# A change to a kernel

A Trainium2 kernel in Tile for eight cores. Each change is traced through the code before it is run; then its result is given, and at the end why.

## The inputs

From the reference program:

~~~python
D_MODEL = 1024
BATCH = 1
SEQ = 2048
DEPTH = 1
N_META = 16
D_MIX = D_MODEL
D_CONV = D_MIX // 2
CONV_WIDTH = 31
GLA_HEADS = 4
GLA_DV = (D_MIX - D_CONV) // GLA_HEADS
GLA_DK = GLA_DV // 2
GLA_GATE_RANK = 16
GLA_TAU = 16.0
CHUNK = 64
D_FF = 4 * D_MODEL
LN_EPS = 1e-5
DEEPNORM_ALPHA = (2.0 * DEPTH) ** 0.25
DEEPNORM_BETA = (8.0 * DEPTH) ** -0.25
SPLIT_SIZES = (D_CONV, D_CONV,
               GLA_HEADS * GLA_DK, GLA_HEADS * GLA_DK,
               GLA_HEADS * GLA_DV, GLA_HEADS * GLA_DV,
               GLA_GATE_RANK)
D_IN = sum(SPLIT_SIZES)
SPLIT_IDX = tuple(int(i) for i in np.cumsum(SPLIT_SIZES)[:-1])
kernel_name = "hymba_conformer_gla_deepnorm"
_first_inputs = setup_float32
_narrow_inputs = setup_float32
~~~

The reference program's inputs, by name, type and shape, before any split over the cores:

~~~text
x: bfloat16 [1, 2048, 1024]
meta_tokens: bfloat16 [16, 1024]
ln_in_g: bfloat16 [1024]
ln_in_b: bfloat16 [1024]
w_in: bfloat16 [1, 1024, 2576]
conv_w: bfloat16 [1, 31, 512]
conv_b: bfloat16 [1, 512]
conv_ln_g: bfloat16 [1, 512]
conv_ln_b: bfloat16 [1, 512]
gate_up: bfloat16 [1, 16, 256]
gate_bias: bfloat16 [1, 256]
gla_norm_g: bfloat16 [1, 128]
w_out: bfloat16 [1, 1024, 1024]
ln1_g: bfloat16 [1, 1024]
ln1_b: bfloat16 [1, 1024]
w_ff1: bfloat16 [1, 1024, 4096]
w_ff2: bfloat16 [1, 4096, 1024]
ln2_g: bfloat16 [1, 1024]
ln2_b: bfloat16 [1, 1024]
~~~

## The kernel

This version passes the check below.

~~~python
import numpy as np
import ml_dtypes
from concourse import mybir, bass
from concourse.libnrt import PhysicalAddress, get_dma_mask_from_physical, logical_to_physical_core_id
F32 = mybir.dt.float32
BF = mybir.dt.bfloat16
U16 = mybir.dt.uint16
AF = mybir.ActivationFunctionType
OP = mybir.AluOpType
ET = mybir.EngineType
ALPHA = 2.0 ** 0.25
EPS = 1e-5
GROUPS = [list(range(8))]
KT = 8
TOK = 256
HALO = 32
NT = TOK + HALO
def input_shard_spec():
    return {}
def _tables():
    ident = np.eye(128, dtype=np.float32)
    s = np.arange(128)[:, None]
    c = np.arange(128)[None, :]
    mask = ((s // 64 == c // 64) & (s <= c)).astype(np.float32)
    stack = (np.arange(128)[:, None] % 32 == np.arange(32)[None, :]).astype(np.float32)
    consts = np.concatenate([ident, mask, stack], axis=1).astype(ml_dtypes.bfloat16)
    percore = np.zeros((8, 30), np.float32)
    for r in range(8):
        percore[r, 0] = 1.0 if r == 0 else 0.0
        percore[r, 1] = 0.0 if r == 0 else 1.0
        for p in range(2):
            for j in range(7):
                percore[r, 2 + 7 * p + j] = 1.0 if j < r else 0.0
                percore[r, 16 + 7 * p + j] = 0.0 if j < r else 1.0
    selh = np.zeros((8, 48, 32), np.float32)
    for r in range(8):
        for i in range(16):
            selh[r, i, i] = 1.0
            selh[r, 32 + i if r == 0 else 16 + i, 16 + i] = 1.0
    return consts, percore, selh.reshape(384, 32).astype(ml_dtypes.bfloat16)
def kernel(tc, ins, outs):
    nc = tc.nc
    out = outs[0][0]
    consts_np, percore_np, selh_np = _tables()
    consts_d = nc.inline_tensor(consts_np, name="consts_tab")
    percore_d = nc.inline_tensor(percore_np, name="percore_tab")
    selh_d = nc.inline_tensor(selh_np, name="selh_tab")
    pid = nc.partition_id()
    x = ins["x"][0]
    w_in = ins["w_in"][0].rearrange("(k p) c -> p k c", p=128)
    w_out = ins["w_out"][0].rearrange("(k p) c -> p k c", p=128)
    w1 = ins["w_ff1"][0].rearrange("(k p) c -> p k c", p=128)
    w2 = ins["w_ff2"][0].rearrange("(f p) c -> p f c", p=128)
    from contextlib import ExitStack
    with ExitStack() as es:
        P = es.enter_context(tc.tile_pool(name="p", bufs=1))
        W = es.enter_context(tc.tile_pool(name="w", bufs=1))
        T = es.enter_context(tc.tile_pool(name="t", bufs=2))
        E_cm = tc.tile_pool(name="e", bufs=1)
        E = E_cm.__enter__()
        PS = es.enter_context(tc.tile_pool(name="ps", bufs=8, space=bass.MemoryType.PSUM))
        es.enter_context(tc.manual_schedule())
        def ps(shape, dt=F32):
            return PS.tile(shape, dt, tag="ps", name="ps")
        V, A, G, M = nc.vector, nc.scalar, nc.gpsimd, nc.tensor
        xt = [E.tile([128, 1024], BF, name=f"x{t}", tag=("vt", "yb")[t]) for t in range(2)]
        xh = E.tile([48, 1024], BF, name="xh", tag="xh_osq")
        consts = P.tile([128, 288], BF, name="consts")
        pc = P.tile([128, 30], F32, name="pc")
        vrow = E.tile([18, 128], BF, name="vrow")
        cw = E.tile([32, 512], BF, name="cw")
        gup = E.tile([128, 256], BF, name="gup")
        vrowb = E.tile([32, 128], BF, name="vrowb")
        warm = P.tile([128, 512], BF, name="warm")
        selh = E.tile([48, 32], BF, name="selh")
        nhalf = P.tile([128, 1], F32, name="nhalf")
        G.memset(nhalf[:], -0.5)
        row = lambda ap: ap.rearrange("(r f) -> r f", f=128)
        for t in range(2):
            for q, eng in ((0, nc.sync), (1, nc.scalar)):
                eng.dma_start(xt[t][:, q * 512:(q + 1) * 512], x[bass.ds(pid * TOK + t * 128, 128), q * 512:(q + 1) * 512])
        hoff = (pid * TOK + 2048 - 32) % 2048
        nc.sync.dma_start(xh[0:32, :], x[bass.ds(hoff, 32), :])
        nc.scalar.dma_start(consts[:], consts_d[:, :])
        nc.sync.dma_start(xh[32:48, :], ins["meta_tokens"][:, :])
        nc.scalar.dma_start(vrow[0:8, :], row(ins["ln_in_g"]))
        nc.sync.dma_start(vrow[8:16, :], row(ins["ln_in_b"]))
        G.dma_start(vrow[16:18, :], row(ins["gate_bias"][0]))
        G.dma_start(selh[:], selh_d[bass.ds(pid * 48, 48), :])
        G.dma_start(pc[:], percore_d[bass.ds(pid, 1), :].partition_broadcast(128))
        V.memset(cw[:], 0.0)
        G.dma_start(cw[0:31, :], ins["conv_w"][0])
        G.memset(warm[:], 1.0)
        V.memset(gup[:], 0.0)
        voff = {"ln_in_g": 0, "ln_in_b": 8, "gate_bias": 16, "conv_b": 18, "conv_ln_g": 22, "conv_ln_b": 26, "gla_norm_g": 30, "ln1_g": 31, "ln1_b": 39}
        nvec = 29
        wg = W.tile([128, 8, 32], BF, name="wg")
        V.memset(wg[:], 0.0)
        wk = W.tile([128, 8, 256], BF, name="wk")
        wv = W.tile([128, 8, 512], BF, name="wv", tag="w8", bufs=6)
        wcv = W.tile([128, 8, 512], BF, name="wcv", tag="w8", bufs=6)
        wcg = W.tile([128, 8, 512], BF, name="wcg", tag="w8", bufs=6)
        wq = W.tile([128, 8, 256], BF, name="wq")
        wr = W.tile([128, 8, 512], BF, name="wr", tag="w8", bufs=6)
        nc.sync.dma_start(wv[:, 0:4], w_in[:, 0:4, 1536:2048])
        nc.sync.dma_start(wv[:, 4:8], w_in[:, 4:8, 1536:2048])
        nc.sync.dma_start(wg[:, :, 0:16], w_in[:, :, 2560:2576])
        nc.sync.dma_start(wk[:], w_in[:, :, 1280:1536])
        nc.sync.dma_start(wcg[:], w_in[:, :, 512:1024])
        nc.sync.dma_start(vrowb[0:4, :], row(ins["conv_b"][0]))
        nc.sync.dma_start(wcv[:], w_in[:, :, 0:512])
        nc.sync.dma_start(vrowb[4:8, :], row(ins["conv_ln_g"][0]))
        nc.sync.dma_start(vrowb[8:12, :], row(ins["conv_ln_b"][0]))
        nc.sync.dma_start(vrowb[12:13, :], row(ins["gla_norm_g"][0]))
        nc.sync.dma_start(vrowb[13:21, :], row(ins["ln1_g"][0]))
        nc.sync.dma_start(vrowb[21:29, :], row(ins["ln1_b"][0]))
        nc.sync.dma_start(wq[:], w_in[:, :, 1024:1280])
        nc.sync.dma_start(wr[:], w_in[:, :, 2048:2560])
        wo = [W.tile([128, 4, 1024], BF, name=f"wo{i}", tag="w8", bufs=6) for i in range(2)]
        for i in range(2):
            nc.sync.dma_start(wo[i][:], w_out[:, 4 * i:4 * i + 4, :])
        ident = consts[:, 0:128]
        stack = consts[:, 256:288]
        amask = consts[:, 128:256].bitcast(U16)
        epst = P.tile([128, 1], F32, name="epst")
        A.activation(epst[:], nhalf[:], AF.Softplus)
        rst = E.tile([128, NT], F32, name="rst")
        V.memset(rst[:], 1.0)
        for c in (0, 16, 32, 96, 160, 224):
            V.memset(rst[:, c:c + 1], 0.0)
        AT = [E.tile([128, 4, 128], BF, name=f"AT{h}") for h in range(2)]
        for h in range(2):
            V.memset(AT[h][:], 0.0)
        ones1 = E.tile([128, 128], BF, name="ones1")
        V.memset(ones1[:], 1.0)
        onesc = E.tile([128, 128], BF, name="onesc")
        V.memset(onesc[:], 1.0 / 512)
        onese = E.tile([128, 32], BF, name="onese")
        G.memset(onese[:], 1.0 / 128)
        kdm4 = E.tile([128, 2, 4, 32], BF, name="kdm4")
        G.memset(kdm4[:], 0.0)
        gsc = E.tile([128, 2, 7], F32, name="gsc")
        G.memset(gsc[:], 0.0)
        gini = E.tile([128, 2, 7], F32, name="gini")
        G.memset(gini[:], 0.0)
        G.memset(gini[:, :, 0:1], 1.0)
        def rstd(ve, n, w=1):
            rs = T.tile([128, w], F32, name=f"rs{w}", bufs=4)
            G.tensor_tensor(out=rs[:n], in0=ve, in1=nhalf[:n].to_broadcast([n, w]), op=OP.pow)
            return rs
        def ln_stats(srcs, n):
            st = T.tile([128, 2, 6], F32, name="st", bufs=4)
            for i, s_ in enumerate(srcs):
                V.bn_stats(st[:n, i, :], s_)
            mv = T.tile([128, 2], F32, name="mv", bufs=4)
            V.bn_aggr(mv[:n], st[:n])
            ve = T.tile([128, 1], F32, name="ve", bufs=4)
            V.tensor_scalar(out=ve[:n], in0=mv[:n, 1:2], scalar1=EPS, scalar2=None, op0=OP.add)
            return mv, rstd(ve[:n], n)
        pwarm = ps([128, 512])
        for _ in range(5):
            M.matmul(pwarm[:], lhsT=warm[:, 0:128], rhs=warm[:], start=True, stop=True)
        sT = E.tile([128, 8, NT], BF, name="sT")
        xn = [E.tile([128, 1024], BF, name=f"xn{t}", tag=f"xn{t}") for t in range(2)]
        xnh = E.tile([48, 1024], BF, name="xnh", tag="xnh_co")
        vec = P.tile([128, 48], F32, name="vec")
        ngb = P.tile([128, 2], F32, name="ngb")
        def vcol(n, i):
            return vec[:, voff[n] + i:voff[n] + i + 1]
        hsum = T.tile([48, 1], F32, name="hsum")
        hmu = T.tile([48, 1], F32, name="hmu")
        hsq = T.tile([48, 1], F32, name="hsq")
        A.activation(xnh[:], xh[:], AF.Copy, accum_out=hsum[:])
        A.activation(hmu[:], hsum[:], AF.Copy, scale=-1.0 / 1024)
        mv0, rs0 = ln_stats([xt[0][:, 0:512], xt[0][:, 512:1024]], 128)
        nb0 = T.tile([128, 1], F32, name="nb")
        st1 = T.tile([128, 2, 6], F32, name="st", bufs=4)
        V.bn_stats(st1[:, 0, :], xt[1][:, 0:512])
        V.tensor_scalar(out=nb0[:], in0=mv0[:, 0:1], scalar1=rs0[:], scalar2=-1.0, op0=OP.mult, op1=OP.mult)
        V.tensor_scalar(out=xn[0][:, 0:512], in0=xt[0][:, 0:512], scalar1=mv0[:, 0:1], scalar2=rs0[:], op0=OP.subtract, op1=OP.mult)
        A.activation(xn[0][:, 512:1024], xt[0][:, 512:1024], AF.Identity, bias=nb0[:], scale=rs0[:])
        V.bn_stats(st1[:, 1, :], xt[1][:, 512:1024])
        A.activation(xnh[:], xh[:], AF.Square, bias=hmu[:], accum_out=hsq[:])
        mv1 = T.tile([128, 2], F32, name="mv", bufs=4)
        V.bn_aggr(mv1[:], st1[:])
        ve1 = T.tile([128, 1], F32, name="ve", bufs=4)
        V.tensor_scalar(out=ve1[:], in0=mv1[:, 1:2], scalar1=EPS, scalar2=None, op0=OP.add)
        rs1 = rstd(ve1[:], 128)
        pv = ps([128, 18], BF)
        M.transpose(pv[:], vrow[:], ident[:18, :18])
        V.tensor_copy(vec[:, 0:18], pv[:])
        V.tensor_scalar(out=ngb[:], in0=vec[:, 16:18], scalar1=-1.0, scalar2=None, op0=OP.mult)
        V.tensor_scalar(out=xn[1][:], in0=xt[1][:], scalar1=mv1[:, 0:1], scalar2=rs1[:], op0=OP.subtract, op1=OP.mult)
        hve = T.tile([48, 1], F32, name="hve")
        V.tensor_scalar(out=hve[:], in0=hsq[:], scalar1=1.0 / 1024, scalar2=EPS, op0=OP.mult, op1=OP.add)
        rsh = rstd(hve[:], 48)
        cwr = E.tile([32, 16, 4, 32], BF, name="cwr", tag="cwr")
        for g in range(4):
            G.dma_start(gup[32 * g:32 * g + 16, :], ins["gate_up"][0])
        G.tensor_copy(cwr[:], cw[:].rearrange("q (g c) -> q g c", c=32).unsqueeze(2).to_broadcast([32, 16, 4, 32]))
        def tr_mm(xsrc):
            pts = []
            for q4 in range(2):
                pt = ps([128, 4, 128], BF)
                pts.append(pt)
                for j in range(4):
                    k = 4 * q4 + j
                    M.transpose(pt[:, j, :], xsrc[:, k * 128:(k + 1) * 128], ident)
            return pts
        def evac(pts, g, b, dstf):
            for j in range(4):
                A.activation(dstf(j), pts[0][:, j, :], AF.Identity, bias=vcol(b, j), scale=vcol(g, j))
                V.tensor_scalar(out=dstf(4 + j), in0=pts[1][:, j, :], scalar1=vcol(g, 4 + j), scalar2=vcol(b, 4 + j), op0=OP.mult, op1=OP.add)
        def tr_evac(xsrc, t, g, b, dstf):
            evac(tr_mm(xsrc), g, b, dstf)
        def keep_warm(n):
            for _ in range(n):
                M.matmul(pwarm[:], lhsT=warm[:, 0:128], rhs=warm[:], start=True, stop=True)
        vt = E.tile([128, 2, 512], BF, name="vt", tag="vt")
        vm = E.tile([128, 512], BF, name="vm")
        KO = (0, 4, 1, 5, 2, 6, 3, 7)
        def vproj(p_, t, ks):
            for i in ks:
                k = KO[i]
                M.matmul(p_[:], lhsT=sT[:, k, HALO + t * 128:HALO + (t + 1) * 128], rhs=wv[:, k, :], start=(i == 0), stop=(i == KT - 1))
        pts0 = tr_mm(xn[0])
        evac(pts0, "ln_in_g", "ln_in_b", lambda k: sT[:, k, HALO:HALO + 128])
        keep_warm(2)
        pv0 = ps([128, 512])
        pv1 = ps([128, 512])
        vproj(pv0, 0, range(0, 2))
        pts1 = tr_mm(xn[1])
        evac(pts1, "ln_in_g", "ln_in_b", lambda k: sT[:, k, HALO + 128:NT])
        V.tensor_scalar(out=xnh[:], in0=xh[:], scalar1=hmu[:], scalar2=rsh[:48], op0=OP.add, op1=OP.mult)
        vproj(pv0, 0, range(2, 8))
        vproj(pv1, 1, range(0, 4))
        pth = ps([128, 8, 32])
        for k in range(8):
            M.matmul(pth[:, k, :], lhsT=xnh[:, k * 128:(k + 1) * 128], rhs=selh[:], start=True, stop=True)
        vproj(pv1, 1, range(4, 8))
        hT = E.tile([128, 8, 32], BF, name="hT")
        V.tensor_tensor(out=hT[:], in0=pth[:], in1=vec[:, 0:8].unsqueeze(2).to_broadcast([128, 8, 32]), op=OP.mult)
        V.tensor_tensor(out=sT[:, :, 0:HALO], in0=hT[:], in1=vec[:, 8:16].unsqueeze(2).to_broadcast([128, 8, 32]), op=OP.add)
        A.activation(vt[:, 0, :], pv0[:], AF.Copy)
        sTa = E.tile([128, 8, TOK], BF, name="sTa")
        V.tensor_scalar(out=sTa[:], in0=sT[:, :, HALO:NT], scalar1=ALPHA, scalar2=None, op0=OP.mult)
        def proj(w, c0, m, lo, hi):
            p_ = ps([128, hi - lo])
            for k in range(KT):
                M.matmul(p_[:m, :], lhsT=w[:, k, c0:c0 + m], rhs=sT[:, k, lo:hi], start=(k == 0), stop=(k == KT - 1))
            return p_
        pg = ps([128, NT])
        for k in range(KT):
            g = k % 4
            M.matmul(pg[32 * g:32 * g + 32, :], lhsT=wg[:, k, :], rhs=sT[:, k, 0:NT], start=(k < 4), stop=(k >= 4), tile_position=(0, 32 * g))
        pwt = ps([128, 16, 32])
        for c in range(16):
            M.matmul(pwt[:, c, :], lhsT=cwr[:, c].rearrange("q j c -> q (j c)"), rhs=ident[:32, :32], start=True, stop=True)
        wt4 = E.tile([128, 16, 8], BF, name="wt4")
        for j in range(4):
            A.activation(wt4[32 * j:32 * j + 32], pwt[32 * j:32 * j + 32, :, j::4], AF.Copy)
        dg = E.tile([128, 16, 8, 32], BF, name="dg", tag="dg")
        for ct in range(4):
            G.tensor_tensor(out=dg[:, 4 * ct:4 * ct + 4], in0=wt4[:, 4 * ct:4 * ct + 4].unsqueeze(3).to_broadcast([128, 4, 8, 32]),
                            in1=stack.unsqueeze(1).unsqueeze(1).to_broadcast([128, 4, 8, 32]), op=OP.mult)
        gd = E.tile([128, NT], BF, name="gd")
        V.tensor_copy(gd[:], pg[:])
        A.activation(vt[:, 1, :], pv1[:], AF.Copy)
        pk = [proj(wk, 0, 128, 0, NT)]
        eb = E.tile([128, 2, NT], F32, name="eb")
        ke = E.tile([128, 2, NT], BF, name="ke")
        bcs = E.tile([128, 2, NT], F32, name="bcs")
        kd = E.tile([128, 2, TOK], BF, name="kd")
        sps = []
        for p in range(2):
            pz = ps([128, NT])
            M.matmul(pz[:], lhsT=gup[:, p * 128:(p + 1) * 128], rhs=gd[:], start=True, stop=True)
            sp = E.tile([128, NT], F32, name="sp", bufs=2)
            A.activation(sp[:], pz[:], AF.Softplus, bias=ngb[:, p:p + 1], scale=-1.0)
            sps.append(sp)
        A.activation(epst[:], nhalf[:], AF.Exp)
        pk.append(proj(wk, 128, 128, 0, NT))
        for p in range(2):
            V.tensor_tensor_scan(bcs[:, p, :], rst[:], sps[p][:], 0.0, OP.mult, OP.add)
        enb = [E.tile([128, NT], F32, name="enb", bufs=2) for _ in range(2)]
        for p in range(2):
            A.activation(enb[p][:], bcs[:, p, :], AF.Exp, scale=1.0 / 16)
            A.activation(eb[:, p, :], bcs[:, p, :], AF.Exp, scale=-1.0 / 16)
        for p in range(2):
            V.tensor_tensor(out=ke[:, p, :], in0=pk[p][:], in1=enb[p][:], op=OP.mult)
            for n in range(4):
                e = HALO + 64 * (n + 1)
                V.tensor_scalar(out=kd[:, p, 64 * n:64 * (n + 1)], in0=ke[:, p, e - 64:e], scalar1=eb[:, p, e - 1:e], scalar2=None, op0=OP.mult)
            V.tensor_scalar(out=kdm4[:, p, :, 16:32], in0=ke[:, p, 16:32].unsqueeze(1).to_broadcast([128, 4, 16]),
                            scalar1=eb[:, p, 31:32], scalar2=pc[:, 0:1], op0=OP.mult, op1=OP.mult)
        pvm = ps([128, 512])
        for k in range(KT):
            g = k % 4
            M.matmul(pvm[32 * g:32 * g + 32, :], lhsT=sT[:, k, 0:32], rhs=wv[:, k, :], start=(k < 4), stop=(k >= 4), tile_position=(0, 32 * g))
        A.activation(vm[:], pvm[:], AF.Copy)
        hc = E.tile([128, 4, NT + 2], BF, name="hc")
        V.memset(hc[:, :, NT:NT + 2], 0.0)
        def conv_in(ct):
            pgt = proj(wcg, ct * 128, 128, 0, NT)
            th = E.tile([128, NT], BF, name="th", bufs=2)
            A.activation(th[:], pgt[:], AF.Tanh, scale=0.5)
            pvl = proj(wcv, ct * 128, 128, 0, NT)
            tv = E.tile([128, NT], BF, name="tv", bufs=2)
            A.activation(tv[:], pvl[:], AF.Copy, scale=0.5)
            return th, tv
        def conv_gate(ct, thv):
            th, tv = thv
            V.scalar_tensor_tensor(out=hc[:, ct, 0:NT], in0=th[:], scalar=1.0, in1=tv[:], op0=OP.add, op1=OP.mult)
            V.tensor_scalar(out=hc[:, ct, 0:16], in0=hc[:, ct, 0:16], scalar1=pc[:, 1:2], scalar2=None, op0=OP.mult)
        kdt = E.tile([128, 2, 2, 128], BF, name="kdt")
        kdmt = E.tile([128, 2, 128], BF, name="kdmt")
        Pn = E.tile([128, 5, 2], F32, name="Pn")
        V.memset(Pn[:, 0, :], 1.0)
        thv0 = conv_in(0)
        ptk = ps([128, 2, 3, 128], BF)
        for p in range(2):
            for t in range(2):
                M.transpose(ptk[:, p, t, :], kd[:, p, t * 128:(t + 1) * 128], ident)
            M.transpose(ptk[:, p, 2, :], kdm4[:, p].rearrange("q a b -> q (a b)"), ident)
        V.tensor_copy(kdmt[:], ptk[:, :, 2, :])
        for p in range(2):
            V.tensor_copy(kdt[:, p], ptk[:, p, 0:2, :])
        conv_gate(0, thv0)
        thv1 = conv_in(1)
        dsm = ps([128, 2, 128])
        for p in range(2):
            for hh in range(2):
                h = 2 * p + hh
                M.matmul(dsm[64 * hh:64 * hh + 64, p, :], lhsT=kdmt[:, p, 64 * hh:64 * hh + 64], rhs=vm[:, h * 128:(h + 1) * 128], start=True, stop=True)
        dsp = [ps([128, 2, 2, 128]) for _ in range(2)]
        for t in range(2):
            for p in range(2):
                for hf in range(2):
                    for hh in range(2):
                        h = 2 * p + hh
                        M.matmul(dsp[hf][64 * hh:64 * hh + 64, t, p, :], lhsT=kdt[64 * hf:64 * hf + 64, p, t, 64 * hh:64 * hh + 64],
                                 rhs=vt[64 * hf:64 * hf + 64, t, h * 128:(h + 1) * 128], start=True, stop=True)
        for n in range(4):
            e = HALO + 64 * (n + 1)
            V.tensor_tensor(out=Pn[:, n + 1, :], in0=Pn[:, n, :], in1=eb[:, :, e - 1], op=OP.mult)
        Sl = E.tile([128, 4, 2, 128], F32, name="Sl")
        pay = E.tile([128, 260], U16, name="pay")
        allp = E.tile([128, 8, 260], U16, name="allp")
        V.tensor_copy(Sl[:, 0], dsm[:])
        conv_gate(1, thv1)
        for n in range(4):
            e = HALO + 64 * (n + 1)
            for p in range(2):
                dst = Sl[:, n + 1, p, :] if n < 3 else pay[:, p * 128:(p + 1) * 128].bitcast(BF)
                V.scalar_tensor_tensor(out=dst, in0=Sl[:, n, p, :], scalar=eb[:, p, e - 1:e], in1=dsp[n % 2][:, n // 2, p, :], op0=OP.mult, op1=OP.add)
        V.tensor_copy(pay[:, 256:260].bitcast(F32), Pn[:, 4, :])
        with tc.collective(replica_groups=GROUPS, shared_outs=[allp[:]], sems=1) as cc:
            inc = cc.remote_dma_broadcast_einops(allp[:], pay[:], remote_sem=cc.sems[0], repeat="R p f -> S p R f")
            cc.wait_inc(cc.sems[0], inc, acquire=[allp[:]])
        gate_d = P.tile([1, 8], U16, name="gate_d")
        nc.sync.dma_start(gate_d[:], allp[0:1, 0, 0:8])
        w1t = []
        for i in range(3):
            t_ = W.tile([128, 8, 1024], BF, name=f"w1_{i}", tag="w16", bufs=3)
            for q in range(2):
                nc.sync.dma_start(t_[:, 4 * q:4 * q + 4, :], w1[:, 4 * q:4 * q + 4, i * 1024:(i + 1) * 1024])
            w1t.append(t_)
        yb = E.tile([128, 4, TOK], BF, name="yb", tag="yb")
        NQ = 284
        def conv_rep(ct):
            hc4 = E.tile([128, 4, NQ], BF, name="hc4", bufs=4)
            for i in range(4):
                pb = ps([128, NQ])
                for j in range(4):
                    M.matmul(pb[32 * j:32 * j + 32, :], lhsT=ident[32 * i:32 * i + 32, 32 * i:32 * i + 32], rhs=hc[32 * i:32 * i + 32, ct, 2 + j:2 + j + NQ],
                             start=True, stop=True, tile_position=(32 * i, 32 * j))
                if i % 2:
                    A.activation(hc4[:, i, :], pb[:], AF.Copy)
                else:
                    V.tensor_copy(hc4[:, i, :], pb[:])
            return hc4
        def conv_mm(ct, hc4):
            py = ps([128, TOK])
            for m in range(8):
                for i in range(4):
                    M.matmul(py[32 * i:32 * i + 32, :], lhsT=dg[:, 4 * ct + i, m, :], rhs=hc4[:, i, 4 * m:4 * m + TOK], start=(m == 0), stop=(m == 7), tile_position=(0, 32 * i))
            A.activation(yb[:, ct, :], py[:], AF.Identity, bias=vcol("conv_b", ct))
        h4 = [None] * 4
        h4[0] = conv_rep(0)
        thv2 = conv_in(2)
        h4[1] = conv_rep(1)
        conv_gate(2, thv2)
        pvb = ps([128, 32], BF)
        M.transpose(pvb[:, :nvec], vrowb[:nvec, :], ident[:nvec, :nvec])
        V.tensor_copy(vec[:, 18:18 + nvec], pvb[:, :nvec])
        thv3 = conv_in(3)
        h4[2] = conv_rep(2)
        conv_gate(3, thv3)
        A.activation(epst[:], nhalf[:], AF.Silu)
        qe = E.tile([128, 2, TOK], BF, name="qe")
        def qproj(p):
            pq = proj(wq, p * 128, 128, HALO, NT)
            V.scalar_tensor_tensor(out=qe[:, p, :], in0=pq[:], scalar=0.125, in1=eb[:, p, HALO:NT], op0=OP.mult, op1=OP.mult)
        qproj(0)
        h4[3] = conv_rep(3)
        qproj(1)
        def scores(hh):
            pa = ps([128, 4, 128])
            for t in range(2):
                for p in range(2):
                    M.matmul(pa[:, 2 * t + p, :], lhsT=ke[64 * hh:64 * hh + 64, p, HALO + t * 128:HALO + (t + 1) * 128],
                             rhs=qe[64 * hh:64 * hh + 64, p, t * 128:(t + 1) * 128], start=True, stop=True)
            V.copy_predicated(AT[hh][:], amask.unsqueeze(1).to_broadcast([128, 4, 128]), pa[:])
        allD = allp[:, 0:7, 256:260].bitcast(F32).rearrange("q j p -> q p j")
        Dm = E.tile([128, 2, 7], F32, name="Dm")
        mj = pc[:, 2:16].rearrange("q (p j) -> q p j", p=2)
        V.tensor_tensor(out=Dm[:], in0=allD, in1=mj, op=OP.mult)
        V.tensor_tensor(out=Dm[:], in0=Dm[:], in1=pc[:, 16:30].rearrange("q (p j) -> q p j", p=2), op=OP.add)
        V.tensor_copy(gsc[:, :, 1:7], Dm[:, :, 6:0:-1])
        wj = E.tile([128, 2, 7], F32, name="wj")
        V.tensor_tensor_scan(wj[:].rearrange("q p j -> q (p j)"), gsc[:].rearrange("q p j -> q (p j)"), gini[:].rearrange("q p j -> q (p j)"), 0.0, OP.mult, OP.add)
        V.tensor_tensor(out=wj[:], in0=wj[:], in1=mj[:, :, ::-1], op=OP.mult)
        wdg = E.tile([128, 2, 7, 128], BF, name="wdg", tag="cwr")
        for j in range(7):
            V.tensor_scalar(out=wdg[:, 0, j, :], in0=ident, scalar1=wj[:, 0, 6 - j:7 - j], scalar2=None, op0=OP.mult)
            if j < 3:
                V.tensor_scalar(out=wdg[:, 1, j, :], in0=ident, scalar1=wj[:, 1, 6 - j:7 - j], scalar2=None, op0=OP.mult)
            else:
                A.activation(wdg[:, 1, j, :], ident, AF.Copy, scale=wj[:, 1, 6 - j:7 - j])
        conv_mm(0, h4[0])
        conv_mm(1, h4[1])
        conv_mm(2, h4[2])
        conv_mm(3, h4[3])
        qg = E.tile([128, 2, TOK], BF, name="qg")
        for p in range(2):
            G.tensor_tensor(out=qg[:, p].rearrange("q (n c) -> q n c", n=4), in0=qe[:, p].rearrange("q (n c) -> q n c", n=4),
                            in1=Pn[:, 0:4, p].unsqueeze(2).to_broadcast([128, 4, 64]), op=OP.mult)
        Slb = E.tile([128, 4, 2, 128], BF, name="Slb")
        G.tensor_copy(Slb[:], Sl[:])
        sr = E.tile([128, 4, TOK], BF, name="sr")
        def rproj(h):
            pr = proj(wr, h * 128, 128, HALO, NT)
            A.activation(sr[:, h, :], pr[:], AF.Silu)
        rproj(0)
        pmean = ps([128, TOK])
        for ct in range(4):
            M.matmul(pmean[:], lhsT=onesc[:], rhs=yb[:, ct, :], start=(ct == 0), stop=(ct == 3))
        yc = E.tile([128, 4, TOK], BF, name="yc", tag="xn0")
        ysq = E.tile([128, 4, TOK], BF, name="ysq", tag="xn1")
        for ct in range(4):
            V.tensor_tensor(out=yc[:, ct, :], in0=yb[:, ct, :], in1=pmean[:], op=OP.subtract)
            A.activation(ysq[:, ct, :], yc[:, ct, :], AF.Square)
        pS = ps([128, 2, 128])
        for p in range(2):
            for j in range(7):
                M.matmul(pS[:, p, :], lhsT=wdg[:, p, j, :], rhs=allp[:, j, p * 128:(p + 1) * 128].bitcast(BF), start=(j == 0), stop=(j == 6))
        Sinb = E.tile([128, 2, 128], BF, name="Sinb")
        A.activation(Sinb[:], pS[:], AF.Copy)
        scores(0)
        scores(1)
        rproj(1)
        pvr = ps([128, 2])
        for t in range(2):
            for ct in range(4):
                M.matmul(pvr[:, t:t + 1], lhsT=ysq[:, ct, t * 128:(t + 1) * 128], rhs=onesc[:, 0:1], start=(t == 0 and ct == 0), stop=(ct == 3), skip_group_check=True)
        crs = E.tile([128, 2], F32, name="crs")
        V.tensor_scalar(out=crs[:], in0=pvr[:], scalar1=EPS, scalar2=None, op0=OP.add)
        crp = rstd(crs[:], 128, 2)
        cdg = E.tile([128, 2, 128], BF, name="cdg")
        for t in range(2):
            V.tensor_scalar(out=cdg[:, t, :], in0=ident, scalar1=crp[:, t:t + 1], scalar2=None, op0=OP.mult)
        osq = E.tile([128, 2, 4, 128], BF, name="osq", tag="xh_osq")
        og = E.tile([128, 2, 4, 128], F32, name="og", tag="dg")
        go = E.tile([128, 2, 4, 128], BF, name="go")
        def attn_mm(t):
            po = [ps([128, 2, 128]) for _ in range(2)]
            for hh in range(2):
                for p in range(2):
                    M.matmul(po[hh][:, p, :], lhsT=vt[:, t, (2 * p + hh) * 128:(2 * p + hh + 1) * 128], rhs=AT[hh][:, 2 * t + p, :],
                             start=(p == 0), stop=False, skip_group_check=True)
            for c in range(2):
                n = 2 * t + c
                for p in range(2):
                    for hh in range(2):
                        M.matmul(po[hh][:, p, c * 64:(c + 1) * 64], lhsT=Slb[64 * hh:64 * hh + 64, n, p, :], rhs=qe[64 * hh:64 * hh + 64, p, n * 64:(n + 1) * 64],
                                 start=False, stop=False, skip_group_check=True)
            for p in range(2):
                for hh in range(2):
                    M.matmul(po[hh][:, p, :], lhsT=Sinb[64 * hh:64 * hh + 64, p, :], rhs=qg[64 * hh:64 * hh + 64, p, t * 128:(t + 1) * 128],
                             start=False, stop=True, skip_group_check=True)
            return po
        def attn_sq(t, po):
            for hh in range(2):
                A.activation(osq[:, t, 2 * hh:2 * hh + 2, :], po[hh][:], AF.Square)
        def attn_og(t, po):
            for hh in range(2):
                V.scalar_tensor_tensor(out=og[:, t, 2 * hh:2 * hh + 2, :], in0=po[hh][:], scalar=vcol("gla_norm_g", 0),
                                       in1=sr[:].rearrange("q (p h) c -> q h p c", h=2)[:, hh, :, t * 128:(t + 1) * 128], op0=OP.mult, op1=OP.mult)
        def rms_mm(t):
            pss = ps([128, 4])
            for c in range(4):
                M.matmul(pss[:, c:c + 1], lhsT=osq[:, t, c, :], rhs=onese[:, 0:1], start=True, stop=True, skip_group_check=True)
            return pss
        def rms_pow(pss):
            gve = T.tile([128, 4], F32, name="gve")
            V.tensor_scalar(out=gve[:], in0=pss[:], scalar1=EPS, scalar2=None, op0=OP.add)
            return rstd(gve[:], 128, 4)
        def rms_dg(grs):
            gdg = T.tile([128, 4, 128], BF, name="gdg")
            for c in range(4):
                V.tensor_scalar(out=gdg[:, c, :], in0=ident, scalar1=grs[:, c:c + 1], scalar2=None, op0=OP.mult)
            return gdg
        def gout(t, gdg):
            pb = ps([128, 4, 128])
            M.matmul(pb[:], lhsT=ones1[:], rhs=gdg[:], start=True, stop=True)
            V.tensor_tensor(out=go[:, t], in0=og[:, t], in1=pb[:], op=OP.mult)
        def residual(pm, src, t):
            for k in range(KT):
                M.matmul(pm[k // 4][:, (k % 4) * 128:(k % 4 + 1) * 128], lhsT=src[:, k, t * 128:(t + 1) * 128], rhs=ident,
                         start=(k % 4 == 0), stop=False, skip_group_check=True)
        def mix0(t):
            r_ = [ps([128, 512]) for _ in range(2)]
            residual(r_, sTa, t)
            return r_
        def mix1(t):
            for k in range(4):
                for hf in range(2):
                    M.matmul(pm[t][hf][:], lhsT=co[:, k, t * 128:(t + 1) * 128], rhs=wo[0][:, k, hf * 512:(hf + 1) * 512], start=False, stop=False, skip_group_check=True)
        def mix2(t):
            for hf in range(2):
                for k in range(4):
                    M.matmul(pm[t][hf][:], lhsT=go[:, t, 2 * (k % 2) + k // 2, :], rhs=wo[1][:, k, hf * 512:(hf + 1) * 512], start=False, stop=(k == 3), skip_group_check=True)
        s1T = P.tile([128, 8, TOK], BF, name="s1T")
        def ln1(t):
            mv, rs = ln_stats([pm[t][0][:], pm[t][1][:]], 128)
            nb = T.tile([128, 1], F32, name="nb")
            V.tensor_scalar(out=nb[:], in0=mv[:, 0:1], scalar1=rs[:], scalar2=-1.0, op0=OP.mult, op1=OP.mult)
            sn = T.tile([128, 1024], BF, name="sn")
            V.tensor_scalar(out=sn[:, 0:512], in0=pm[t][0][:], scalar1=mv[:, 0:1], scalar2=rs[:], op0=OP.subtract, op1=OP.mult)
            A.activation(sn[:, 512:1024], pm[t][1][:], AF.Identity, bias=nb[:], scale=rs[:])
            return sn
        po0 = attn_mm(0)
        attn_sq(0, po0)
        rproj(2)
        pcr = ps([128, TOK])
        for t in range(2):
            M.matmul(pcr[:, t * 128:(t + 1) * 128], lhsT=ones1[:], rhs=cdg[:, t, :], start=True, stop=True)
        pss0 = rms_mm(0)
        grs0 = rms_pow(pss0)
        co = E.tile([128, 4, TOK], BF, name="co", tag="xnh_co")
        def conv_out(ct):
            V.tensor_tensor(out=yc[:, ct, :], in0=yc[:, ct, :], in1=pcr[:], op=OP.mult)
            A.activation(co[:, ct, :], yc[:, ct, :], AF.Silu, bias=vcol("conv_ln_b", ct), scale=vcol("conv_ln_g", ct))
        po1 = attn_mm(1)
        conv_out(0)
        attn_sq(1, po1)
        conv_out(1)
        rproj(3)
        conv_out(2)
        gdg0 = rms_dg(grs0)
        pss1 = rms_mm(1)
        pm = [mix0(0)]
        grs1 = rms_pow(pss1)
        attn_og(0, po0)
        conv_out(3)
        gout(0, gdg0)
        attn_og(1, po1)
        gdg1 = rms_dg(grs1)
        pm.append(mix0(1))
        mix1(0)
        mix2(0)
        gout(1, gdg1)
        mix1(1)
        sn0 = ln1(0)
        mix2(1)
        tr_evac(sn0, 0, "ln1_g", "ln1_b", lambda k: s1T[:, k, 0:128])
        sn1 = ln1(1)
        E_cm.__exit__(None, None, None)
        F = es.enter_context(tc.tile_pool(name="f", bufs=1, reuse_waits="tile"))
        w1_3 = F.tile([128, 8, 1024], BF, name="w1_3")
        for q in range(2):
            nc.sync.dma_start(w1_3[:, 4 * q:4 * q + 4, :], w1[:, 4 * q:4 * q + 4, 3072:4096])
        w1t.append(w1_3)
        w2t = []
        for i in range(6):
            t_ = W.tile([128, 4, 1024], BF, name=f"w2_{i}", tag="w8", bufs=6)
            nc.sync.dma_start(t_[:], w2[:, 4 * i:4 * i + 4, :])
            w2t.append(t_)
        for i in range(6, 8):
            t_ = F.tile([128, 4, 1024], BF, name=f"w2_{i}")
            nc.sync.dma_start(t_[:], w2[:, 4 * i:4 * i + 4, :])
            w2t.append(t_)
        g2b = F.tile([128, 1024], BF, name="g2b")
        b2b = F.tile([128, 1024], BF, name="b2b")
        nc.sync.dma_start(g2b[:], ins["ln2_g"][0:1, :].partition_broadcast(128))
        nc.sync.dma_start(b2b[:], ins["ln2_b"][0:1, :].partition_broadcast(128))
        hf_ = F.tile([128, 32, TOK], BF, name="hff")
        s1Ta = F.tile([128, 8, TOK], BF, name="s1Ta")
        def ff1(m, lo, hi):
            p_ = ps([128, hi - lo])
            for k in range(KT):
                M.matmul(p_[:], lhsT=w1t[m // 8][:, k, (m % 8) * 128:(m % 8 + 1) * 128], rhs=s1T[:, k, lo:hi], start=(k == 0), stop=(k == KT - 1))
            r = T.tile([128, TOK], BF, name="rl", bufs=3)
            A.activation(r[:, :hi - lo], p_[:], AF.Relu)
            return r
        def ffsq(m, lo, hi, r):
            V.tensor_tensor(out=hf_[:, m, lo:hi], in0=r[:, :hi - lo], in1=r[:, :hi - lo], op=OP.mult)
        PRE = 10
        for m in range(6):
            ffsq(m, 0, 128, ff1(m, 0, 128))
        tr_evac(sn1, 1, "ln1_g", "ln1_b", lambda k: s1T[:, k, 128:256])
        for m in range(6, PRE):
            ffsq(m, 0, 128, ff1(m, 0, 128))
        for m in range(PRE):
            ffsq(m, 128, 256, ff1(m, 128, 256))
        V.tensor_scalar(out=s1Ta[:], in0=s1T[:], scalar1=ALPHA, scalar2=None, op0=OP.mult)
        for m in range(PRE, 32):
            ffsq(m, 0, 256, ff1(m, 0, 256))
        yt = [F.tile([128, 1024], BF, name=f"y{t}") for t in range(2)]
        gat = [W.tile([128, 7, 1024], BF, name=f"gat{t}", tag="w16", bufs=3) for t in range(2)]
        oview = out.rearrange("(r t p) d -> t p r d", p=128, t=2)
        HV = [slice(0, 512), slice(512, 1024)]
        def ff2(t):
            pf = [ps([128, 512]) for _ in range(2)]
            residual(pf, s1Ta, t)
            for hf in range(2):
                for f in range(32):
                    M.matmul(pf[hf][:], lhsT=hf_[:, f, t * 128:(t + 1) * 128], rhs=w2t[f // 4][:, f % 4, HV[hf]], start=False, stop=(f == 31), skip_group_check=True)
            mv, rs = ln_stats([pf[0][:], pf[1][:]], 128)
            yn = F.tile([128, 512], F32, name="yn", bufs=1)
            V.scalar_tensor_tensor(out=yn[:, HV[0]], in0=pf[0][:], scalar=mv[:, 0:1], in1=g2b[:, HV[0]], op0=OP.subtract, op1=OP.mult)
            nb = T.tile([128, 1], F32, name="nb")
            V.tensor_scalar(out=nb[:], in0=mv[:, 0:1], scalar1=rs[:], scalar2=-1.0, op0=OP.mult, op1=OP.mult)
            y2 = F.tile([128, 512], BF, name="y2", bufs=1)
            A.activation(y2[:], pf[1][:], AF.Identity, bias=nb[:], scale=rs[:])
            V.scalar_tensor_tensor(out=yt[t][:, HV[0]], in0=yn[:, HV[0]], scalar=rs[:], in1=b2b[:, HV[0]], op0=OP.mult, op1=OP.add)
            V.tensor_tensor(out=y2[:], in0=y2[:], in1=g2b[:, HV[1]], op=OP.mult)
            V.tensor_tensor(out=yt[t][:, HV[1]], in0=y2[:], in1=b2b[:, HV[1]], op=OP.add)
        with tc.collective(replica_groups=GROUPS, shared_outs=[gat[0][:], gat[1][:]], sems=4) as cc:
            for t in range(2):
                ff2(t)
                for arm in tc.SwitchCoreId([ET.Pool, ET.SP], n=128):
                    rank = arm.logical % 8
                    dst = logical_to_physical_core_id(arm.logical - rank, arm.node_id_4, trn_type="TRN2")
                    if rank == 0:
                        tot = 0
                        for r in range(1, 8):
                            src = logical_to_physical_core_id(arm.logical + r, arm.node_id_4, trn_type="TRN2")
                            tot += bin(get_dma_mask_from_physical(src, dst)).count("1")
                        if t == 0:
                            cc.wait_entry_barrier(synchronizes=[gat[0][:], gat[1][:]])
                        nc.sync.dma_start(oview[t, :, 0, :], yt[t][:])
                        for hf in range(2):
                            cc.wait_inc(cc.sems[2 * t + hf], tot, acquire=[gat[t][:, :, HV[hf]]])
                            nc.sync.dma_start(oview[t, :, 1:, HV[hf]], gat[t][:, :, HV[hf]])
                    else:
                        mask = get_dma_mask_from_physical(arm.pa.phys, dst)
                        pa_ = PhysicalAddress.from_phys(dst, node_id=arm.node_id_4)
                        for hf in range(2):
                            cc.remote_dma(gat[t][:, rank - 1, HV[hf]], yt[t][:, HV[hf]], remote_sem=cc.sems[2 * t + hf], pid=pa_.pnc, routing_id=pa_.rid, dma_engine_mask=mask)
~~~

## The check

Each version is built for the chip and then run in the instruction-level simulator with its race detector on. The run must end, and the outputs must be finite and agree with the reference within bounds. A version can fail by a data race, a semaphore race, a deadlock, NaN or inf, wrong values, a read of memory that it has not written, or a refusal by the build. The simulator fills memory that was never written with NaN and refuses most reads of bytes that still belong to an earlier tile. Tile gives a tile its slot at its first write; tiles of one tag take their slots in the order in which the code first writes them, while other ready work may be reordered; a deadlock over slots is found when the kernel is built.

## Change 1, to the kernel above

~~~diff
--- before.py
+++ after.py
@@ -89,9 +89,9 @@
         G.dma_start(selh[:], selh_d[bass.ds(pid * 48, 48), :])
         G.dma_start(pc[:], percore_d[bass.ds(pid, 1), :].partition_broadcast(128))
         V.memset(cw[:], 0.0)
+        V.memset(gup[:], 0.0)
+        G.dma_start(gup[:].rearrange("(g r) c -> g r c", r=32)[:, 0:16, :], ins["gate_up"][0].unsqueeze(0).to_broadcast([4, 16, 256]))
         G.dma_start(cw[0:31, :], ins["conv_w"][0])
-        G.memset(warm[:], 1.0)
-        V.memset(gup[:], 0.0)
         voff = {"ln_in_g": 0, "ln_in_b": 8, "gate_bias": 16, "conv_b": 18, "conv_ln_g": 22, "conv_ln_b": 26, "gla_norm_g": 30, "ln1_g": 31, "ln1_b": 39}
         nvec = 29
         wg = W.tile([128, 8, 32], BF, name="wg")
@@ -135,15 +135,7 @@
         V.memset(ones1[:], 1.0)
         onesc = E.tile([128, 128], BF, name="onesc")
         V.memset(onesc[:], 1.0 / 512)
-        onese = E.tile([128, 32], BF, name="onese")
-        G.memset(onese[:], 1.0 / 128)
-        kdm4 = E.tile([128, 2, 4, 32], BF, name="kdm4")
-        G.memset(kdm4[:], 0.0)
-        gsc = E.tile([128, 2, 7], F32, name="gsc")
-        G.memset(gsc[:], 0.0)
-        gini = E.tile([128, 2, 7], F32, name="gini")
-        G.memset(gini[:], 0.0)
-        G.memset(gini[:, :, 0:1], 1.0)
+        V.memset(warm[:], 1.0)
         def rstd(ve, n, w=1):
             rs = T.tile([128, w], F32, name=f"rs{w}", bufs=4)
             G.tensor_tensor(out=rs[:n], in0=ve, in1=nhalf[:n].to_broadcast([n, w]), op=OP.pow)
@@ -173,12 +165,9 @@
         A.activation(xnh[:], xh[:], AF.Copy, accum_out=hsum[:])
         A.activation(hmu[:], hsum[:], AF.Copy, scale=-1.0 / 1024)
         mv0, rs0 = ln_stats([xt[0][:, 0:512], xt[0][:, 512:1024]], 128)
-        nb0 = T.tile([128, 1], F32, name="nb")
         st1 = T.tile([128, 2, 6], F32, name="st", bufs=4)
         V.bn_stats(st1[:, 0, :], xt[1][:, 0:512])
-        V.tensor_scalar(out=nb0[:], in0=mv0[:, 0:1], scalar1=rs0[:], scalar2=-1.0, op0=OP.mult, op1=OP.mult)
-        V.tensor_scalar(out=xn[0][:, 0:512], in0=xt[0][:, 0:512], scalar1=mv0[:, 0:1], scalar2=rs0[:], op0=OP.subtract, op1=OP.mult)
-        A.activation(xn[0][:, 512:1024], xt[0][:, 512:1024], AF.Identity, bias=nb0[:], scale=rs0[:])
+        V.tensor_scalar(out=xn[0][:], in0=xt[0][:], scalar1=mv0[:, 0:1], scalar2=rs0[:], op0=OP.subtract, op1=OP.mult)
         V.bn_stats(st1[:, 1, :], xt[1][:, 512:1024])
         A.activation(xnh[:], xh[:], AF.Square, bias=hmu[:], accum_out=hsq[:])
         mv1 = T.tile([128, 2], F32, name="mv", bufs=4)
@@ -195,8 +184,15 @@
         V.tensor_scalar(out=hve[:], in0=hsq[:], scalar1=1.0 / 1024, scalar2=EPS, op0=OP.mult, op1=OP.add)
         rsh = rstd(hve[:], 48)
         cwr = E.tile([32, 16, 4, 32], BF, name="cwr", tag="cwr")
-        for g in range(4):
-            G.dma_start(gup[32 * g:32 * g + 16, :], ins["gate_up"][0])
+        onese = E.tile([128, 32], BF, name="onese")
+        G.memset(onese[:], 1.0 / 128)
+        kdm4 = E.tile([128, 2, 4, 32], BF, name="kdm4")
+        G.memset(kdm4[:], 0.0)
+        gsc = E.tile([128, 2, 7], F32, name="gsc")
+        G.memset(gsc[:], 0.0)
+        gini = E.tile([128, 2, 7], F32, name="gini")
+        G.memset(gini[:], 0.0)
+        G.memset(gini[:, :, 0:1], 1.0)
         G.tensor_copy(cwr[:], cw[:].rearrange("q (g c) -> q g c", c=32).unsqueeze(2).to_broadcast([32, 16, 4, 32]))
         def tr_mm(xsrc):
             pts = []
@@ -212,7 +208,10 @@
                 A.activation(dstf(j), pts[0][:, j, :], AF.Identity, bias=vcol(b, j), scale=vcol(g, j))
                 V.tensor_scalar(out=dstf(4 + j), in0=pts[1][:, j, :], scalar1=vcol(g, 4 + j), scalar2=vcol(b, 4 + j), op0=OP.mult, op1=OP.add)
         def tr_evac(xsrc, t, g, b, dstf):
-            evac(tr_mm(xsrc), g, b, dstf)
+            pts = tr_mm(xsrc)
+            for j in range(4):
+                V.tensor_scalar(out=dstf(j), in0=pts[0][:, j, :], scalar1=vcol(g, j), scalar2=vcol(b, j), op0=OP.mult, op1=OP.add)
+                A.activation(dstf(4 + j), pts[1][:, j, :], AF.Identity, bias=vcol(b, 4 + j), scale=vcol(g, 4 + j))
         def keep_warm(n):
             for _ in range(n):
                 M.matmul(pwarm[:], lhsT=warm[:, 0:128], rhs=warm[:], start=True, stop=True)
@@ -598,8 +597,9 @@
         s1Ta = F.tile([128, 8, TOK], BF, name="s1Ta")
         def ff1(m, lo, hi):
             p_ = ps([128, hi - lo])
-            for k in range(KT):
-                M.matmul(p_[:], lhsT=w1t[m // 8][:, k, (m % 8) * 128:(m % 8 + 1) * 128], rhs=s1T[:, k, lo:hi], start=(k == 0), stop=(k == KT - 1))
+            for i in range(KT):
+                k = KO[i] if m == 0 else i
+                M.matmul(p_[:], lhsT=w1t[m // 8][:, k, (m % 8) * 128:(m % 8 + 1) * 128], rhs=s1T[:, k, lo:hi], start=(i == 0), stop=(i == KT - 1))
             r = T.tile([128, TOK], BF, name="rl", bufs=3)
             A.activation(r[:, :hi - lo], p_[:], AF.Relu)
             return r
~~~

### Trace

1. The hunks in order:
   - Hunk 1: `V.memset(gup[:], 0.0)` moves up. One Pool-queue DMA now fills `gup` through a four-group view. `G.memset(warm[:], 1.0)` goes.
   - Hunk 2: `V.memset(warm[:], 1.0)` is added. The Pool memsets of `onese`, `kdm4`, `gsc` and `gini` leave this place.
   - Hunk 3: `nb0` (tag `nb`) is dropped, and `xn[0]` is written by one Vector instruction.
   - Hunk 4: the four `gup` DMAs go, and the Pool memsets arrive before `cwr`.
   - Hunk 5: `tr_evac` swaps which engine evacuates which half.
   - Hunk 6: `ff1` walks k in `KO` order for m == 0.

2. Hunk 1, sizes. Does the source match the destination? `gup` is [128, 256] BF. `rearrange("(g r) c -> g r c", r=32)` gives [4, 32, 256], and `[:, 0:16, :]` gives [4, 16, 256]. `ins["gate_up"][0]` is [16, 256], because the old DMA copied it into 16 partitions. `unsqueeze(0).to_broadcast([4, 16, 256])` makes [4, 16, 256]. The shapes agree. The source repeats, which a DMA source may do. No destination element is named twice.

3. Hunk 1, order. `V.memset(gup[:], 0.0)` stands before the DMA, and both use the tile `gup`. Tile tracks write after write and makes the DMA wait for the memset. The first reader is `M.matmul(pz[:], lhsT=gup[:, p * 128:(p + 1) * 128], ...)`, much later, which waits on the DMA. As named accesses, these are ordered.

4. Hunk 1, addressing. Which bytes does the destination reach? A row of `gup` is 256 elements, or 512 bytes. In flat indexing, g steps 32 rows (8192 elements), r steps one row (256 elements) and c steps 1. The pattern is therefore [[8192, 4], [256, 16], [1, 256]]. The second dim steps whole partitions. The Trainium skill's DMA page states that, for an SBUF-side pattern whose non-leading dim steps partitions, the DGE takes the partition from dim 0 only and applies later steps inside that partition's row. It says the transfer builds and runs, and the data lands in unrelated bytes.

5. The trips by hand, with the intended target first:
   - g = 0, r = 0: partition 0, bytes 0 to 511 of `gup`, correct.
   - g = 0, r = 1: intended partition 1. By that rule it is partition 0 at byte 512, past the row.
   - g = 1, r = 8: intended partition 40. By the rule it is partition 32 at byte 4096.
   - g = 3, r = 15: intended partition 111. By the rule it is partition 96 at bytes 7680 to 8191.
   
   Only partitions 0, 32, 64 and 96 would receive their row. In each, 7680 bytes beyond `gup` would be overwritten. The exemption for a destination walked through a DGE shape register is not visible here: the pattern is static. The removed loop `gup[32 * g:32 * g + 16, :]` used dim 0 alone.

6. The consequence. Partitions 1 to 15 of each group keep the memset zeros, so `gup` contributes one gate rank out of 16. `pz` is then a different but finite projection. `Softplus`, the scan and both `Exp` calls follow from it, so the decays and the attention outputs shift. Neighbouring tiles in the E pool may also be damaged. Their addresses are not printed, so which ones cannot be named.

7. Hunk 2, `warm`. Is it written before the first matmul? `V.memset(warm[:], 1.0)` comes before `pwarm = ps([128, 512])` and its five matmuls. The tile and its shape are unchanged, and all 512 columns are written.

8. Hunk 3. Does any reader of `nb0` remain? Its only reader was the removed `A.activation(xn[0][:, 512:1024], ...)`. The new `V.tensor_scalar` writes all 1024 columns of `xn[0]`, with `mv0[:, 0:1]` and `rs0[:]` as [128, 1] F32 scalars, the same form as the `xn[1]` line. Tag `nb` in T has two slots. Its remaining users, `ln1` and `ff2`, allocate four tiles, and each is read soon after it is written. No slot cycle arises.

9. Hunk 4, moved memsets. The first later touches are `V.tensor_scalar(out=kdm4[:, p, :, 16:32], ...)`, `V.tensor_copy(gsc[:, :, 1:7], ...)`, the `gini[:]` scan and the `onese[:, 0:1]` matmuls. All stand after the new place. The two `gini` memsets keep their order on the same tile, and Tile tracks that overlap. None of these names shares a tag with another tile, so the first-write order of tags is untouched. `cwr` is still written before `wdg`, which takes the same tag.

10. Hunk 5. `tr_evac` now serves only `sn0` and `sn1`. Vector writes j = 0..3 from `pts[0]` and Scalar writes 4 + j from `pts[1]`. Each `pts` entry is its own PSUM tile in its own bank, so the two engines stay on separate banks. All eight k of `s1T` are still written. `vcol("ln1_g", j)` spans columns 31 to 38 and `ln1_b` spans 39 to 46, all inside the 47 columns written.

11. Hunk 6. `KO = (0, 4, 1, 5, 2, 6, 3, 7)` is a permutation. For m = 0, i = 0 gives k = 0 with `start`, i = 3 gives k = 5, and i = 7 gives k = 7 with `stop`. Each product enters the sum once, so only the rounding order changes.

12. Weighing. Every hunk except the `gup` copy closes on a printed line. That copy has legal shapes and ordering, but its second SBUF dim steps partitions, which by the stated rule loses 60 of the 64 rows. The forecast is finite but wrong gate values. It is held with limited certainty, because a simulator that resolves the flat pattern row by row would give the intended copy.

Verdict before the run: it gives wrong values (chance of passing: 42 in 100).

### Result

The version read memory that it had not written, or went out of bounds.

~~~text
concourse.bass_interp.WorkerFailure: Worker process crashed during simulation: 1 (exit code 1), 2 (exit code 1), 3 (exit code 1), 4 (exit code 1), 5 (exit code 1), 6 (exit code 1), 7 (exit code 1), 8 (exit code 1)
Worker 1 raised ValueError: gup_125: access pattern [[8192, 4], [1, 4096]] at element offset 0, with 2-byte elements, spans bytes [0, 8192) of each partition, counted from the tensor's first byte there, but the tensor's bytes there are [0, 512). On trn2 a run past the end does not wrap into the next partition: it lands on whatever is allocated after the tensor in the same one. Keep the access inside the tensor, or allocate one tensor that covers the whole range
(The other workers' errors are in this exception's `raised`, and on stderr.)
~~~

## Trying a fix

Steps 4 and 5 found this fault. The message's [[8192, 4], [1, 4096]] is `gup[:].rearrange("(g r) c -> g r c", r=32)[:, 0:16, :]` with r and c merged, 16 * 256 = 4096 elements; they span bytes [0, 8192) where `gup_125` has [0, 512). Four copies with partitions in dim 0 are needed.

~~~diff
--- before.py
+++ after.py
@@ -91,5 +91,6 @@
         V.memset(cw[:], 0.0)
         V.memset(gup[:], 0.0)
-        G.dma_start(gup[:].rearrange("(g r) c -> g r c", r=32)[:, 0:16, :], ins["gate_up"][0].unsqueeze(0).to_broadcast([4, 16, 256]))
+        for g in range(4):
+            G.dma_start(gup[32 * g:32 * g + 16, :], ins["gate_up"][0])
         G.dma_start(cw[0:31, :], ins["conv_w"][0])
         voff = {"ln_in_g": 0, "ln_in_b": 8, "gate_bias": 16, "conv_b": 18, "conv_ln_g": 22, "conv_ln_b": 26, "gla_norm_g": 30, "ln1_g": 31, "ln1_b": 39}
~~~

Each copy now names partitions 32g to 32g + 15 through dim 0 and stays inside the 512 bytes of its row, so the refused pattern is gone. The copies keep their early place behind `V.memset(gup[:], 0.0)`, which Tile orders before them. Three more DMAs stand on the Pool queue and no space is added. The remaining risk is a fault in the other hunks that the crash hid, though the trace closed each of them. Chance of passing: 91 in 100.

The patched version passed the check.

The run confirms that four copies through dim 0 close the fault and that the other hunks pass beside them; the patched version was not run on a chip, and no hunk was tested alone. The patch cures the fault and gives up the merge into one DMA, keeping the early place. "Four copies with partitions in dim 0 are needed" is too strong: they suffice, and `conv_rep` shows matmuls spreading 32 partitions over four groups.

## Why change 1 failed

The deciding rule stands on the Trainium skill's DMA page: an SBUF-side pattern takes partitions from dim 0 only. The message reports what follows from it: the later dim runs past the end of `gup` inside the same partition. The page, measured on trn2, says such a DMA builds and runs but mis-addresses, so on a chip every row but the first of each group would land in unrelated bytes; this kernel was not run there. Before the change, each copy named its own partition slice through dim 0.

The trace in hindsight. The real cause was found: steps 4 and 5 hold. The error is in steps 6 and 12, which turned the overrun into "finite but wrong gate values" and forecast wrong values. Step 12 weighed only two simulator behaviours, values computed from damaged memory or a row-by-row reading that gives the intended copy, and left out a refusal at the access. Step 5's own numbers, bytes 7680 to 8191 of a tile whose row ends at 512, already describe an access out of bounds. The run stopped on that access with an error and gave no values to compare. The 42 per cent chance of passing was too high given that static pattern.

Steps 7 to 11 name no other fault, and the patched version passed with the edits they cover left as they were.

To carry over. When several DMAs into partition groups of an SBUF tile are merged into one through a rearranged view, write out the [step, count] pairs: if the later dims merge into one run that reaches past the tile's row, as [1, 4096] does here, forecast an out-of-bounds access. A later dim that steps whole rows reaches past the row as soon as its count is above 1.
